# A change to a kernel

A Trainium2 kernel in Tile. Each change is traced through the code before it is run; then its result is given, and at the end why.

## The inputs

From the reference program:

~~~python
D_MODEL = 1024
BATCH = 1
SEQ = 1024
DEPTH = 2
CHUNK = 64
Q_BLOCK = 128
EPS = 1e-6
ROPE_THETA = 10000.0
RET_HEADS = 4
RET_HEAD_DIM = 64
RET_WIDTH = RET_HEADS * RET_HEAD_DIM
MLA_HEADS = 8
MLA_NOPE = 64
MLA_ROPE = 32
MLA_V = 64
MLA_WIDTH = MLA_HEADS * MLA_V
MLA_Q_RANK = 256
MLA_KV_RANK = 128
GLA_HEADS = 4
GLA_DK = 32
GLA_DV = 64
GLA_KWIDTH = GLA_HEADS * GLA_DK
GLA_WIDTH = GLA_HEADS * GLA_DV
GLA_GATE_RANK = 16
GLA_TAU = 16.0
MIX_WIDTH = RET_WIDTH + MLA_WIDTH + GLA_WIDTH
RET_SPLIT = (RET_WIDTH, RET_WIDTH, RET_WIDTH, RET_WIDTH)
MLA_SPLIT = (MLA_Q_RANK, MLA_KV_RANK, MLA_ROPE, MLA_WIDTH)
GLA_SPLIT = (GLA_KWIDTH, GLA_KWIDTH, GLA_WIDTH, GLA_GATE_RANK, GLA_WIDTH)
IN_COLS = sum(RET_SPLIT) + sum(MLA_SPLIT) + sum(GLA_SPLIT)
kernel_name = "hybrid_retention_mla_gla_streaming_block"
_drawn_inputs = setup_inputs
def setup_inputs(seed: int = 0) -> dict:
    key = jax.random.key(seed)
    ks = jax.random.split(key, 16)
    f32 = jnp.float32
    def normal(k, shape, scale):
        return jax.random.normal(k, shape, f32) * scale
    def gain(k, shape):
        return 1.0 + 0.02 * jax.random.normal(k, shape, f32)
    x = normal(ks[0], (BATCH, SEQ, D_MODEL), 1.0)
    c = normal(ks[1], (BATCH, D_MODEL), 1.0)
    offset = jax.random.randint(ks[2], (BATCH, 1), 0, 4096, dtype=jnp.int32)
    positions = offset + jnp.arange(SEQ, dtype=jnp.int32)[None, :]
    norm_w = gain(ks[3], (DEPTH, D_MODEL))
    ada_w = normal(ks[4], (DEPTH, D_MODEL, 3 * D_MODEL), 0.5 * D_MODEL ** -0.5)
    ada_b = normal(ks[5], (DEPTH, 3 * D_MODEL), 0.02)
    w_in = normal(ks[6], (DEPTH, D_MODEL, IN_COLS), D_MODEL ** -0.5)
    mla_q_norm = gain(ks[7], (DEPTH, MLA_Q_RANK))
    w_uq = normal(ks[8], (DEPTH, MLA_Q_RANK, MLA_HEADS * (MLA_NOPE + MLA_ROPE)), MLA_Q_RANK ** -0.5)
    mla_kv_norm = gain(ks[9], (DEPTH, MLA_KV_RANK))
    w_ukv = normal(ks[10], (DEPTH, MLA_KV_RANK, MLA_HEADS * (MLA_NOPE + MLA_V)), MLA_KV_RANK ** -0.5)
    gla_w_g2 = normal(ks[11], (DEPTH, GLA_GATE_RANK, GLA_KWIDTH), GLA_GATE_RANK ** -0.5)
    gla_b_g2 = normal(ks[12], (DEPTH, GLA_KWIDTH), 0.02)
    gla_norm = gain(ks[13], (DEPTH, GLA_DV))
    w_out = normal(ks[14], (DEPTH, MIX_WIDTH, D_MODEL), MIX_WIDTH ** -0.5)
    final_norm = gain(ks[15], (D_MODEL,))
    return {"x": x, "c": c, "positions": positions, "norm_w": norm_w, "ada_w": ada_w,
            "ada_b": ada_b, "w_in": w_in, "mla_q_norm": mla_q_norm, "w_uq": w_uq,
            "mla_kv_norm": mla_kv_norm, "w_ukv": w_ukv, "gla_w_g2": gla_w_g2,
            "gla_b_g2": gla_b_g2, "gla_norm": gla_norm, "w_out": w_out,
            "final_norm": final_norm}
def setup_inputs(seed=0):
    import zlib
    import numpy as np
    out = dict(_drawn_inputs(seed))
    spreads = {}
    factors = {'norm_w': 7.575,
     'ada_b': 2.802,
     'mla_q_norm': 8.0,
     'w_uq': 2.831,
     'mla_kv_norm': 8.0,
     'gla_b_g2': 8.0,
     'gla_norm': 8.0,
     'final_norm': 2.865}
    for name, (base, spread) in spreads.items():
        noise = np.random.default_rng([zlib.crc32(name.encode()), seed]).standard_normal(out[name].shape)
        drawn = base * np.exp(spread * noise) if base else spread * noise
        out[name] = jnp.asarray(drawn.astype(out[name].dtype))
    for name, factor in factors.items():
        out[name] = (out[name] * factor).astype(out[name].dtype)
    return out
~~~

## The kernel

This version passes the check below. Parts that the changes do not touch are left out, as marked.

~~~python
import numpy as np
import concourse.bass as bass
from concourse import mybir
F32 = mybir.dt.float32
F32R = mybir.dt.float32r
I32 = mybir.dt.int32
AF = mybir.ActivationFunctionType
ALU = mybir.AluOpType
AX = mybir.AxisListType
S = 1024
D = 1024
DEPTH = 2
KT = D // 128
EPS = 1e-6
RH, RD = 4, 64
MH, NOPE, ROPE, MV = 8, 64, 32, 64
GH, GDK, GDV = 4, 32, 64
CHUNK = 64
# ... lines 19 to 26 stand in the diff
def _mtiles():
    t = {}
    halves = np.arange(RH)[:, None] * RD + np.arange(32)[None, :]
    for n, o in (("rq", RQ), ("rk", RK)):
# ... lines 31 to 41 left out
    pt = -np.ones(128, np.int64)
# ... lines 43 to 47 left out
MT = _mtiles()
MIDX = {n: i for i, n in enumerate(MT)}
def _constants():
    i = np.arange(128)
    lg = np.log1p(-np.exp2(-5.0 - np.arange(RH)))
    same = (i[:, None] // CHUNK) == (i[None, :] // CHUNK)
# ... lines 54 to 57 left out
    qw = np.stack([np.exp(lg[2 * a + i // 64][:, None] * (i[None, :] + 1.0)) for a in range(2)], 1)
    sg = np.stack([np.exp(lg[2 * a + i // 64] * 128.0) for a in range(2)], 1)
    bd = (i[:, None] // GDK == (np.arange(256)[None, :] // GDV)).astype(np.float64)
    hm = (i[:, None] // GDK == np.arange(GH)[None, :]).astype(np.float64)
# ... lines 62 to 75 stand in the diff
        off[n] = (o, a.shape[1])
        o += a.shape[1]
        cols.append(a.astype(np.float32))
# ... lines 79 to 93 stand in the diff
        cols = MT[n]
        ok = cols >= 0
        wp[:, :, m * 128 + np.nonzero(ok)[0]] = w_in[:, :, cols[ok]]
    A["wi"] = wp.reshape(L, KT, 128, len(MT), 128).transpose(0, 3, 2, 1, 4).reshape(L, len(MT), 128, 1024)
    wv = np.stack([w_in[:, :, RV:RV + 256], w_in[:, :, GV:GV + 256]], 1)
    A["wv"] = wv.reshape(L, 2, 2, 4, 128, 256).transpose(0, 1, 2, 4, 3, 5).reshape(L, 2, 2, 128, 1024)
    A["wo"] = w_out.reshape(L, KT, 128, KT, 128).transpose(0, 3, 2, 1, 4).reshape(L, KT, 128, 1024)
# ... lines 101 to 111 stand in the diff
    def col(v):
# ... lines 113 to 126 stand in the diff
    def __init__(self, tc, A, dbg=None):
        self.tc, self.nc, self.A = tc, tc.nc, A
        self.dbg = dbg or (lambda *a: None)
        self.n = 0
        self.lab = ""
    def nm(self, b):
        self.n += 1
        return f"{self.lab}{b}_{self.n}"
    def sl(self, shape=(128, 1024), dt=F32, name="s"):
        return self.sp.tile(list(shape), dt, tag="s", name=self.nm(name))
    def pt(self, shape=(128, 512), dt=F32, name="p"):
        return self.pp.tile(list(shape), dt, tag="p", name=self.nm(name))
    def sm(self, shape, name="sm", dt=F32):
        return self.smp.tile(list(shape), dt, tag=f"sm{int(np.prod(shape[1:]))}", name=self.nm(name))
    def ps(self, tag="mm", shape=(128, 512)):
        return self.psp[tag].tile(list(shape), F32, tag=tag, name=self.nm("ps" + tag))
# ... lines 143 to 158 left out
    def cst(self, n):
        o, w = COFF[n]
        return self.c[:, o:o + w]
    def vcol(self, n, i):
        o = VO[n] + i
# ... lines 164 to 195 stand in the diff
        c3 = float(np.float32(two_pi - c1 - c2))
        magic = 12582912.0
# ... lines 198 to 205 stand in the diff
                nc.vector.scalar_tensor_tensor(ang, kk, -cc, ang, ALU.mult, ALU.add)
            nc.vector.tensor_scalar(ang, ang, 3.1415925, -3.1415925, ALU.min, ALU.max)
            s, h, co = self.sl(name="sin"), self.sl(name="hs"), self.sl(name="cos")
            nc.scalar.activation(s, ang, AF.Sin)
# ... lines 210 to 225 left out
    def logsig(self, out, z, t):
        nc = self.nc
        nc.vector.scalar_tensor_tensor(t, z, -1.0, z, ALU.mult, ALU.min)
        nc.scalar.activation(t, t, AF.Exp)
        nc.scalar.activation(t, t, AF.Ln, bias=1.0)
        nc.vector.scalar_tensor_tensor(out, z, 0.0, t, ALU.min, ALU.subtract)
    def silu(self, out, z, t, u, eng=None):
        nc = self.nc
        self.logsig(u, z, t)
        nc.scalar.activation(u, u, AF.Exp)
        (eng or nc.vector).tensor_tensor(out, z, u, ALU.mult)
# ... lines 237 to 241 left out
        nc.scalar.activation(y, y, AF.Exp, scale=-0.5)
# ... lines 243 to 246 left out
    def split(self, hi, lo, src, eng=None):
        nc = self.nc
        nc.scalar.copy(hi, src)
        (eng or nc.gpsimd).tensor_tensor(lo, src, hi.bitcast(F32), ALU.subtract)
    def move(self, out, in_):
# ... lines 252 to 258 stand in the diff
        self.split(hi[:, :w], lo[:, :w], st[:, :w])
        return hi, lo
    def mm3(self, ps, lh, ll, rh, rl, start, stop):
        mm = self.nc.tensor.matmul
# ... lines 263 to 296 stand in the diff
        if k == 0:
            self.ssq = self.pt(name="ssq")
            nc.scalar.activation(self.ssq, xs, AF.Square)
# ... lines 300 to 303 left out
    def rstd_half(self):
        self.lab = "rstd_"
        ps = self.ps()
        self.nc.tensor.matmul(ps, self.ones, self.ssq, start=True, stop=True)
        y, t = self.pt(name="rstd"), self.pt(name="rt")
        self.rstd(y, ps, float(D), t)
        return y
    def make_h(self, l, hf, y):
        self.lab = "mkh_"
# ... lines 313 to 319 stand in the diff
            nc.vector.scalar_tensor_tensor(g[:, 1, :], t, b, g[:, 0, :].bitcast(F32), ALU.add, ALU.subtract)
            self.h[k][hf] = g
    def proj(self, l, name, evict):
        self.lab = f"p{name}_"
        wh, wl = self.load_w(self.A["wi"][l, MIDX[name]])
        for hf in range(2):
            ps = self.ps()
            for k in range(KT):
                g = self.h[k][hf]
                cs = slice(128 * k, 128 * k + 128)
                self.mm3(ps, wh[:, cs], wl[:, cs], g[:, 0, :], g[:, 1, :], k == 0, k == KT - 1)
            evict(hf, ps)
    def proj_copy(self, l, name, scale=1.0, out=None):
        t = out if out is not None else self.sl(name=name)
        def ev(hf, ps):
            self.nc.scalar.activation(t[:, 512 * hf:512 * hf + 512], ps, AF.Copy, scale=scale)
        self.proj(l, name, ev)
        return t
    def proj_v(self, l, j):
        self.lab = "pv_"
        nc = self.nc
        w = [self.load_w(self.A["wv"][l, j, a]) for a in range(2)]
        out = [self.sl((128, 4, 256), name="v") for _ in range(2)]
        for t in range(8):
            ps = self.ps()
            for k in range(KT):
                g = self.h[k][t // 4]
                ts = slice(128 * (t % 4), 128 * (t % 4) + 128)
                cs = slice(256 * (k % 4), 256 * (k % 4) + 256)
                wh, wl = w[k // 4]
                self.mm3(ps[:, :256], g[:, 0, ts], g[:, 1, ts], wh[:, cs], wl[:, cs], k == 0, k == KT - 1)
# ... lines 351 to 359 stand in the diff
        co, si = tab
        a, b = self.sl(name="ra"), self.sl(name="rb")
# ... lines 362 to 378 left out
    def ret_prep(self, l):
# ... lines 380 to 382 left out
        for n in ("rq", "rk"):
# ... lines 384 to 386 left out
            res.append(self.ret_heads(x1, x2))
        return res[0], res[1], v
    def ret_core(self, q, k, v):
        self.lab = "retc_"
# ... lines 391 to 402 stand in the diff
        for i in range(2):
            for a in range(2):
                nc.gpsimd.memset(st[i][a], 0.0)
        out = [self.sl((128, 4, 256), name="ro") for _ in range(2)]
        for t in range(8):
            ts = slice(128 * t, 128 * t + 128)
# ... lines 409 to 417 left out
            o = self.ps()
            for h in range(4):
# ... lines 420 to 427 stand in the diff
                kt = self.ps()
                for a in range(2):
                    nc.tensor.transpose(kt[:, 128 * a:128 * a + 128], k[a][:, ts], self.cst("ident"))
                ks = self.pt((128, 256), name="rks")
# ... lines 432 to 449 left out
    def head_norm(self, o):
        self.lab = "hnorm_"
        nc = self.nc
        for hf in range(2):
            v = o[hf].rearrange("p t (h e) -> p (t h) e", e=64)
            sq = self.sl((128, 16, 64), name="hsq")
            nc.scalar.activation(sq, v, AF.Square)
            ss, y, t = self.sm([128, 16]), self.sm([128, 16]), self.sm([128, 16])
            nc.vector.tensor_reduce(ss, sq, AX.X, ALU.add)
            self.rstd(y, ss, 64.0, t)
            nc.gpsimd.tensor_tensor(v, v, y.unsqueeze(2).to_broadcast([128, 16, 64]), ALU.mult)
    def head_out(self, o, mixed, w=None):
        self.lab = "hout_"
        nc = self.nc
        for hf in range(2):
            for a in range(2):
                ps = self.ps()
                for tt in range(4):
                    nc.tensor.transpose(ps[:, 128 * tt:128 * tt + 128], o[hf][:, tt, 128 * a:128 * a + 128],
                                        self.cst("ident"))
                m = mixed[a][:, 512 * hf:512 * hf + 512]
                if w is None:
                    nc.vector.tensor_tensor(m, ps, m, ALU.mult)
                else:
                    nc.vector.scalar_tensor_tensor(m, ps, w, m, ALU.mult, ALU.mult)
# ... lines 475 to 518 stand in the diff
        mm = nc.tensor.matmul
        out = [self.sl((128, 4, 256), name="go") for _ in range(2)]
        at = [self.pt((128, 4, 128), name="gat") for _ in range(2)]
# ... lines 522 to 527 left out
        for t in range(8):
            ts = slice(128 * t, 128 * t + 128)
# ... lines 530 to 539 left out
            nc.tensor.transpose(kt[:, :128], kl[:, ts], self.cst("ident"))
            ks = self.pt((128, 128), name="gks")
            nc.scalar.copy(ks, kt[:, :128])
            for h in range(4):
                mm(o[:, 64 * h:64 * h + 64], a[:, h, :], vt[:, 64 * h:64 * h + 64], start=(h == 0), stop=False,
                   skip_group_check=True)
            for cc in range(2):
                ch = 2 * t + cc
# ... lines 548 to 553 left out
                mm(u[:, :256], ks[r, :], vt[r, :], start=True, stop=True)
                um = self.gs.tile([128, 256], F32, tag="gum", name=self.nm("gum"), bufs=2)
                nc.vector.tensor_tensor(um, u[:, :256], self.cst("bd"), ALU.mult)
# ... lines 557 to 563 stand in the diff
        return out
    def lat_norm(self, tiles, wname, wi, d):
        self.lab = "latn_"
        nc = self.nc
        res = [[None, None] for _ in tiles]
        for hf in range(2):
            hs = slice(512 * hf, 512 * hf + 512)
            ss = self.pt(name="lss")
            nc.scalar.activation(ss, tiles[0][:, hs], AF.Square)
            if len(tiles) == 2:
                s2 = self.pt(name="lsq")
# ... lines 575 to 587 left out
    def mla_prep(self, l):
        mq = [self.proj_copy(l, f"mq{i}") for i in range(2)]
        mkv = self.proj_copy(l, "mkv")
        ql = self.lat_norm(mq, "qn", 2 * l, 256)
# ... lines 592 to 621 stand in the diff
        nc.vector.tensor_tensor(a[0:48, :], pt[0:48, :], co[0:48, :], ALU.mult)
        nc.gpsimd.tensor_tensor(b[0:16, :], pt[32:48, :], si[32:48, :], ALU.mult)
        nc.gpsimd.tensor_tensor(b[32:48, :], pt[0:16, :], si[0:16, :], ALU.mult)
        nc.vector.tensor_tensor(a[0:16, :], a[0:16, :], b[0:16, :], ALU.subtract)
        nc.vector.tensor_tensor(a[32:48, :], a[32:48, :], b[32:48, :], ALU.add)
# ... lines 627 to 638 stand in the diff
        self.lab = "mv_"
        nc = self.nc
        wh, wl = self.ukv
        cs = slice(512 + 256 * g, 768 + 256 * g)
        vs = {}
        for pr in range(2):
            for hf in range(2):
                vh = self.sl((128, 4, 192), F32R, "vh")
                vl = self.sl((128, 4, 192), F32R, "vl")
# ... lines 648 to 650 left out
        for t in range(8):
            ps = self.ps()
            gt = kvl[t // 4]
            ts = slice(128 * (t % 4), 128 * (t % 4) + 128)
            self.mm3(ps[:, :256], gt[:, 0, ts], gt[:, 1, ts], wh[:, cs], wl[:, cs], True, True)
            for pr in range(2):
                vh, vl = vs[pr, t // 4]
                src = ps[:, 128 * pr:128 * pr + 128].rearrange("p (a e) -> p a e", a=2)
                hv = vh[:, t % 4, :].rearrange("p (a e) -> p a e", a=3)[:, 0::2, :]
                lv = vl[:, t % 4, :].rearrange("p (a e) -> p a e", a=3)[:, 0::2, :]
# ... lines 661 to 667 stand in the diff
        for n in ("q", "k"):
            for hf in range(2):
# ... lines 670 to 696 stand in the diff
            n = 128 * (i + 1)
            for j in range((n + 511) // 512):
                w = min(512, n - 512 * j)
                ps = self.ps()
                nc.tensor.matmul(ps[:, :w], st["qh"][0:96, 128 * i:128 * i + 128],
                                 st["kh"][0:96, 512 * j:512 * j + w], start=True, stop=True)
                last = 512 * j + w == n
                c = w - 64 if last else w
                nc.vector.tensor_reduce(mx[:, i, j:j + 1], ps[:, :c], AX.X, ALU.max)
                if last:
                    nc.vector.tensor_reduce(mx[64:128, i, 2:3], ps[64:128, c:w], AX.X, ALU.max)
# ... lines 708 to 723 stand in the diff
        for hf in range(2):
            acc = self.ps("acc")
            nj = 4 * hf + 4
            for j in range(nj):
                q0 = max(128 * j, 512 * hf)
                w = 512 * (hf + 1) - q0
                qs, ks = slice(q0, q0 + w), slice(128 * j, 128 * j + 128)
                s = self.ps("s")
                mm(s[:, :w], st["kh"][0:97, ks], st["qh"][0:97, qs], start=True, stop=False)
                mm(s[:, :w], st["kh"][0:96, ks], st["ql"][0:96, qs], start=False, stop=False)
# ... lines 734 to 787 stand in the diff
        gran = [[None, None] for _ in range(KT)]
# ... lines 789 to 795 stand in the diff
            t = self.sl(name="x")
            nc.sync.dma_start(t, src[k])
            self.x.append(t)
        self.h = [[None, None] for _ in range(KT)]
        for hf in range(2):
            hs = slice(512 * hf, 512 * hf + 512)
            for m in range(KT):
                self.lab = f"wo{hf}_"
                wh, wl = self.load_w(A["wo"][l, m])
                ps = self.ps()
                for i, k in enumerate(order):
# ... lines 807 to 813 stand in the diff
            if l + 1 < DEPTH:
                self.make_h(l + 1, hf, y)
                if hf == 1:
                    for k in range(KT):
                        nc.sync.dma_start(self.xd[k], self.x[k])
            else:
                for k in range(KT):
                    o = self.pt(name="fo")
                    nc.vector.scalar_tensor_tensor(o, self.x[k][:, hs], self.vcol("fin", k), y, ALU.mult, ALU.mult)
# ... lines 823 to 867 stand in the diff
    import concourse.tile as tile
    from concourse.bass_utils import run_bass_kernel_spmd
    arrays = host_layout(**{k: np.asarray(v) for k, v in inputs.items()})
    nc = bacc.Bacc("TRN2", target_bir_lowering=False, num_devices=1)
    A = {n: nc.dram_tensor(n, a.shape, mybir.dt.from_np(a.dtype), kind="ExternalInput").ap()
         for n, a in arrays.items()}
    A["out"] = nc.dram_tensor("out_0_dram", (KT, 128, S), F32, kind="ExternalOutput").ap()
# ... lines 875 to 879 left out
~~~

## The check

Each version is built for the chip and then run in the instruction-level simulator with its race detector on. The run must end, and the outputs must be finite and agree with the reference within bounds. A version can fail by a data race, a semaphore race, a deadlock, NaN or inf, wrong values, a read of memory that it has not written, or a refusal by the build. The simulator fills memory that was never written with NaN and refuses most reads of bytes that still belong to an earlier tile. Tile gives a tile its slot at its first write; tiles of one tag take their slots in the order in which the code first writes them, while other ready work may be reordered; a deadlock over slots is found when the kernel is built.

## Change 1, to the kernel above

~~~diff
--- before.py
+++ after.py
@@ -19,8 +19,8 @@
 ATT_SCALE = float((NOPE + ROPE) ** -0.5)
 NEG = -3.0e38
 TABLES = "natural_log_exp_and_others"
-NS = 34
-NP = 11
+NS = 30
+NP = 16
 RQ, RK, RV, RZ = 0, 256, 512, 768
 MQ, MKV, MKR, MZ = 1024, 1280, 1408, 1440
 GQ, GK, GV, GG, GZ = 1952, 2080, 2208, 2464, 2480
@@ -62,14 +62,12 @@
     inv = np.stack([10000.0 ** (-(i % 32) / 32.0), 10000.0 ** (-(i % 16) / 16.0)], 1)
     parts = {
         "ident": np.eye(128),
-        "nident": -np.eye(128),
         "dec": dec.reshape(128, -1),
         "kw": np.repeat(kw, RD, axis=1),
         "qw": qw.reshape(128, -1),
         "sg": sg,
         "bd": bd,
         "hm": hm,
-        "inv": inv,
     }
     off, o, cols = {}, 0, []
     for n, a in parts.items():
@@ -79,15 +77,14 @@
     past = same & (i[:, None] <= i[None, :])
     fut = same & (i[:, None] > i[None, :])
     msk = np.concatenate([past, fut], 1).astype(np.int32)
-    return np.ascontiguousarray(np.concatenate(cols, 1)), off, np.ascontiguousarray(msk)
-CST, COFF, MSK = _constants()
+    return np.ascontiguousarray(np.concatenate(cols, 1)), off, np.ascontiguousarray(msk), inv.astype(np.float32)
+CST, COFF, MSK, INV = _constants()
 def host_layout(x, c, positions, norm_w, ada_w, ada_b, w_in, mla_q_norm, w_uq, mla_kv_norm,
                 w_ukv, gla_w_g2, gla_b_g2, gla_norm, w_out, final_norm):
     A = {}
     f = np.float32
     L = DEPTH
     A["xT"] = x[0].T.reshape(KT, 128, S)
-    A["cT"] = c[0].reshape(KT, 128).T
     A["pos"] = np.broadcast_to(positions.astype(np.int32, copy=False).reshape(1, S), (128, S))
     wp = np.zeros((L, D, len(MT) * 128), f)
     for n, m in MIDX.items():
@@ -101,11 +98,11 @@
     uq = w_uq.reshape(L, 256, MH, 96)
     uqp = np.concatenate([uq[..., :64].reshape(L, 256, 512), uq[..., 64:80].reshape(L, 256, 128),
                           uq[..., 80:96].reshape(L, 256, 128)], -1)
-    A["wuq"] = uqp.reshape(L, 2, 128, 2, 3, 128).transpose(0, 3, 2, 4, 1, 5).reshape(L, 2, 128, 768)
+    uqp = uqp.reshape(L, 2, 128, 6, 128).transpose(0, 2, 3, 1, 4).reshape(L, 128, 1536)
+    A["wuqn"], A["wuqr"] = uqp[:, :, :1024], uqp[:, :, 1024:]
     ukv = w_ukv.reshape(L, 128, MH, 128)
     A["wukv"] = np.concatenate([ukv[..., :64].reshape(L, 128, 512), ukv[..., 64:].reshape(L, 128, 512)], -1)
-    A["aw"] = ada_w.reshape(L, KT, 128, 6, 512).transpose(0, 3, 2, 1, 4).reshape(L, 6, 4, 128, 1024) \
-        if False else ada_w.reshape(L, 4, 2, 128, 6, 512).transpose(0, 4, 1, 3, 2, 5).reshape(L, 6, 4, 128, 1024)
+    A["aw"] = ada_w.reshape(L, 4, 2, 128, 6, 512).transpose(0, 4, 1, 3, 2, 5).reshape(L, 6, 4, 128, 1024)
     g2 = np.zeros((L, 128, 128), f)
     g2[:, 64:80] = gla_w_g2
     A["wg2"] = g2
@@ -113,14 +110,15 @@
         return v.reshape(v.shape[0], -1, 128).transpose(2, 0, 1).reshape(128, -1)
     A["vec"] = np.concatenate([
         col(norm_w), col(ada_b), col(mla_q_norm), col(mla_kv_norm), col(gla_b_g2),
-        np.concatenate([gla_norm, gla_norm], 1).T, final_norm.reshape(KT, 128).T], 1)
+        np.concatenate([gla_norm, gla_norm], 1).T, final_norm.reshape(KT, 128).T, INV,
+        c[0].reshape(KT, 128).T], 1)
     A["cst"] = CST
     A["msk"] = MSK
     return {k: np.ascontiguousarray(v) for k, v in A.items()}
 VO = {}
 _o = 0
 for _n, _w in (("normw", DEPTH * 8), ("adab", DEPTH * 24), ("qn", DEPTH * 2), ("kvn", DEPTH),
-               ("gb2", DEPTH), ("gln", DEPTH), ("fin", 8)):
+               ("gb2", DEPTH), ("gln", DEPTH), ("fin", 8), ("inv", 2), ("c", 8)):
     VO[_n] = _o
     _o += _w
 class Builder:
@@ -164,32 +162,30 @@
         return self.vec[:, o:o + 1]
     def setup(self):
         nc, A = self.nc, self.A
+        self.pos_i = self.sl(dt=I32, name="posi")
+        nc.sync.dma_start(self.pos_i, A["pos"])
+        self.vec = self.cp.tile([128, A["vec"].shape[1]], F32, name="vec")
+        nc.sync.dma_start(self.vec, A["vec"])
         self.x = []
         for k in range(KT):
             t = self.sl(name="x")
             nc.sync.dma_start(t, A["xT"][k])
             self.x.append(t)
-        self.vec = self.cp.tile([128, A["vec"].shape[1]], F32, name="vec")
-        nc.scalar.dma_start(self.vec, A["vec"])
-        cT = self.cp.tile([128, KT], F32, name="cT")
-        nc.scalar.dma_start(cT, A["cT"])
         self.c = self.cp.tile([128, CST.shape[1]], F32, name="cst")
-        nc.scalar.dma_start(self.c, A["cst"])
         self.msk = self.cp.tile([128, 256], I32, name="msk")
-        nc.scalar.dma_start(self.msk, A["msk"])
         self.ones = self.cp.tile([128, 128], F32, name="ones")
+        self.reset = self.cp.tile([128, 8, CHUNK], F32, name="reset")
+        nc.gpsimd.memset(self.reset, 1.0)
+        nc.gpsimd.memset(self.reset[:, :, 0:1], 0.0)
         nc.vector.memset(self.ones, 1.0)
-        self.epsb = self.cp.tile([128, 1], F32, name="epsb")
-        nc.vector.memset(self.epsb, EPS)
         self.silc = self.cp.tile([128, KT], F32, name="silc")
-        self.silu(self.silc, cT, self.sm([128, KT]), self.sm([128, KT]))
+        o = VO["c"]
+        self.silu(self.silc, self.vec[:, o:o + KT], self.sm([128, KT]), self.sm([128, KT]))
     def trig(self):
         self.lab = "trig_"
         nc, A = self.nc, self.A
-        pos_i = self.sl(dt=I32, name="posi")
-        nc.scalar.dma_start(pos_i, A["pos"])
         pos = self.sl(name="pos")
-        nc.vector.tensor_copy(pos, pos_i)
+        nc.vector.tensor_copy(pos, self.pos_i)
         two_pi = 2.0 * np.pi
         c1 = 6.28125
         c2 = float(np.float32(np.round((two_pi - c1) * 2 ** 19) / 2 ** 19))
@@ -198,8 +194,7 @@
         self.tab = {}
         for j, n in enumerate(("r", "m")):
             ang, kk = self.sl(name="ang"), self.sl(name="kk")
-            o = COFF["inv"][0]
-            nc.vector.tensor_scalar(ang, pos, self.c[:, o + j:o + j + 1], None, ALU.mult)
+            nc.vector.tensor_scalar(ang, pos, self.vcol("inv", j), None, ALU.mult)
             nc.vector.tensor_scalar(kk, ang, float(1.0 / two_pi), magic, ALU.mult, ALU.add)
             nc.vector.tensor_scalar(kk, kk, magic, None, ALU.subtract)
             for cc in (c1, c2, c3):
@@ -252,7 +247,7 @@
         self.nc.sync.dma_start(out.bitcast(F32), in_.bitcast(F32))
     def load_w(self, ap, w=1024):
         nc = self.nc
-        st = self.wp.tile([128, 1024], F32, tag="wst", name=self.nm("wst"), bufs=2)
+        st = self.wp.tile([128, 1024], F32, tag="wst", name=self.nm("wst"))
         nc.sync.dma_start(st[:, :w], ap)
         hi = self.wp.tile([128, 1024], F32R, tag="wh", name=self.nm("wh"))
         lo = self.wp.tile([128, 1024], F32R, tag="wl", name=self.nm("wl"))
@@ -263,34 +258,31 @@
         mm(ps, lh, rh, start=start, stop=False)
         mm(ps, lh, rl, start=False, stop=False)
         mm(ps, ll, rh, start=False, stop=stop)
-    def ada(self, l, chunks, tag_big=False):
+    def ada(self, l, ch):
+        nc, A = self.nc, self.A
         self.lab = "ada_"
-        nc, A = self.nc, self.A
-        for ch in chunks:
-            acc = self.pt(name="ada")
-            for kp in range(4):
-                if tag_big:
-                    st = self.sl(name="aw")
-                else:
-                    st = self.wp.tile([128, 1024], F32, tag="wst", name=self.nm("aw"), bufs=2)
-                nc.sync.dma_start(st, A["aw"][l, ch, kp])
-                for j in range(2):
-                    k = 2 * kp + j
-                    w = st[:, 512 * j:512 * (j + 1)]
-                    if k == 0:
-                        nc.vector.tensor_scalar(acc, w, self.silc[:, 0:1], None, ALU.mult)
-                    else:
-                        nc.vector.scalar_tensor_tensor(acc, w, self.silc[:, k:k + 1], acc, ALU.mult, ALU.add)
-            ps = self.ps()
-            for j in range(4):
-                nc.tensor.matmul(ps[:, j:j + 1], acc[:, 128 * j:128 * (j + 1)], self.ones[:, 0:1],
-                                 start=True, stop=True)
-            o = VO["adab"] + 24 * l + 4 * ch
-            nc.vector.tensor_tensor(self.mod[l][:, 4 * ch:4 * ch + 4], ps[:, 0:4], self.vec[:, o:o + 4], ALU.add)
-    def ada_fin(self, l):
-        o = VO["normw"] + 8 * l
-        self.nc.vector.scalar_tensor_tensor(self.mod[l][:, 8:16], self.mod[l][:, 8:16], 1.0,
-                                            self.vec[:, o:o + 8], ALU.add, ALU.mult)
+        acc = self.gs.tile([128, 512], F32, tag="ada", name=self.nm("acc"), bufs=1)
+        for k in range(KT):
+            if k % 2 == 0:
+                st = self.wp.tile([128, 1024], F32, tag="wst", name=self.nm("aw"))
+                nc.sync.dma_start(st, A["aw"][l, ch, k // 2])
+            w = st[:, 512 * (k % 2):512 * (k % 2) + 512]
+            if k == 0:
+                nc.vector.tensor_scalar(acc, w, self.silc[:, 0:1], None, ALU.mult)
+            else:
+                nc.vector.scalar_tensor_tensor(acc, w, self.silc[:, k:k + 1], acc, ALU.mult, ALU.add)
+        ps = self.ps()
+        for j in range(4):
+            nc.tensor.matmul(ps[:, j:j + 1], acc[:, 128 * j:128 * (j + 1)], self.ones[:, 0:1],
+                             start=True, stop=True)
+        o = VO["adab"] + 24 * l + 4 * ch
+        m = self.mod[l][ch]
+        nc.vector.tensor_tensor(m, ps[:, 0:4], self.vec[:, o:o + 4], ALU.add)
+        if ch in (2, 3):
+            o = VO["normw"] + 8 * l + 4 * (ch - 2)
+            nc.vector.scalar_tensor_tensor(m, m, 1.0, self.vec[:, o:o + 4], ALU.add, ALU.mult)
+    def modcol(self, l, i):
+        return self.mod[l][i // 4][:, i % 4:i % 4 + 1]
     def sumsq_add(self, k, hf):
         nc = self.nc
         xs = self.x[k][:, 512 * hf:512 * hf + 512]
@@ -313,7 +305,7 @@
         nc = self.nc
         for k in range(KT):
             t = self.pt(name="ht")
-            a, b = self.mod[l][:, 8 + k:9 + k], self.mod[l][:, k:k + 1]
+            a, b = self.modcol(l, 8 + k), self.modcol(l, k)
             nc.vector.scalar_tensor_tensor(t, self.x[k][:, 512 * hf:512 * hf + 512], a, y, ALU.mult, ALU.mult)
             g = self.sl((128, 2, 512), F32R, "h")
             nc.scalar.activation(g[:, 0, :], t, AF.Identity, bias=b)
@@ -351,9 +343,12 @@
             nc.scalar.copy(out[t // 4][:, t % 4, :], ps[:, :256])
         return out
     def proj_silu(self, l, name):
-        z = self.proj_copy(l, name)
-        t, u = self.sl(name="zt"), self.sl(name="zu")
-        self.silu(z, z, t, u, self.nc.gpsimd)
+        z = self.sl(name=name)
+        def ev(hf, ps):
+            v = z[:, 512 * hf:512 * hf + 512]
+            self.nc.scalar.copy(v, ps)
+            self.silu(v, v, self.pt(name="zt"), self.pt(name="zu"), self.nc.gpsimd)
+        self.proj(l, name, ev)
         return z
     def rope(self, x1, x2, tab):
         nc = self.nc
@@ -391,12 +386,6 @@
         nc = self.nc
         mm = nc.tensor.matmul
         qw = self.cst("qw").rearrange("p (a i) -> p a i", a=2)
-        qs = []
-        for a in range(2):
-            t = self.sl((128, 8, 128), name="qs")
-            nc.gpsimd.tensor_tensor(t, q[a].rearrange("p (t i) -> p t i", t=8),
-                                    qw[:, a:a + 1, :].to_broadcast([128, 8, 128]), ALU.mult)
-            qs.append(t)
         dec = self.cst("dec").rearrange("p (h i) -> p h i", h=4)
         st = [[self.cp.tile([128, 128], F32, tag=f"rst{i}{a}", name=self.nm("rst")) for a in range(2)]
               for i in range(2)]
@@ -420,8 +409,11 @@
                 mm(o[:, 64 * h:64 * h + 64], am[:, h, :], vt[:, 64 * h:64 * h + 64],
                    start=(h == 0), stop=(t == 0 and h == 3), skip_group_check=True)
             if t > 0:
+                qs = self.pt((128, 2, 128), name="rqs")
                 for a in range(2):
-                    mm(o[:, 128 * a:128 * a + 128], qs[a][:, t, :], st[t % 2][a], start=False, stop=(a == 1),
+                    nc.gpsimd.tensor_tensor(qs[:, a, :], q[a][:, ts], qw[:, a, :], ALU.mult)
+                for a in range(2):
+                    mm(o[:, 128 * a:128 * a + 128], qs[:, a, :], st[t % 2][a], start=False, stop=(a == 1),
                        skip_group_check=True)
             nc.scalar.copy(out[t // 4][:, t % 4, :], o[:, :256])
             if t < 7:
@@ -475,44 +467,43 @@
     def gla_prep(self, l):
         self.lab = "glap_"
         nc = self.nc
-        v = self.proj_v(l, 1)
-        self.ptile = self.proj_copy(l, "pt")
-        q = self.proj_copy(l, "gq")
-        k = self.proj_copy(l, "gk", scale=float(GDK ** -0.5))
+        q, k = [], []
+        def evict(to, scale):
+            def ev(hf, ps):
+                t = self.pt(name="gqk")
+                nc.scalar.activation(t, ps, AF.Copy, scale=scale)
+                to.append(t)
+            return ev
         wg = self.pt((128, 128), name="wg2")
         nc.sync.dma_start(wg, self.A["wg2"][l])
-        z = self.sl(name="gz")
-        for hf in range(2):
+        self.proj(l, "gq", evict(q, 1.0))
+        self.proj(l, "gk", evict(k, float(GDK ** -0.5)))
+        self.lab = "glap_"
+        qp, qn, kp, kn, kl = [self.sl(name="g" + n) for n in ("qp", "qn", "kp", "kn", "kl")]
+        ea = self.gs.tile([128, 16], F32, tag="gea", name=self.nm("gea"), bufs=1)
+        inv = 1.0 / 16.0
+        for hf in range(2):
+            hs = slice(512 * hf, 512 * hf + 512)
             ps = self.ps()
-            hs = slice(512 * hf, 512 * hf + 512)
             nc.tensor.matmul(ps, wg, self.ptile[:, hs], start=True, stop=True)
-            nc.scalar.activation(z[:, hs], ps, AF.Identity, bias=self.vcol("gb2", l))
-        t = self.sl(name="gt")
-        self.logsig(z, z, t)
-        one = self.sl(name="gone")
-        nc.gpsimd.memset(one, 1.0)
-        nc.gpsimd.memset(one.rearrange("p (c j) -> p c j", j=CHUNK)[:, :, 0:1], 0.0)
-        cum = t
-        nc.vector.tensor_tensor_scan(cum, one, z, 0.0, ALU.mult, ALU.add)
-        self.dbg("cum", cum)
-        c3 = cum.rearrange("p (c j) -> p c j", j=CHUNK)
-        inv = 1.0 / 16.0
-        ep, en, el = one, z, self.sl(name="gel")
-        nc.scalar.activation(ep, cum, AF.Exp, scale=inv)
-        nc.scalar.activation(en, cum, AF.Exp, scale=-inv)
-        nc.vector.tensor_tensor(el.rearrange("p (c j) -> p c j", j=CHUNK),
-                                c3[:, :, CHUNK - 1:CHUNK].to_broadcast([128, 16, CHUNK]), c3, ALU.subtract)
-        nc.scalar.activation(el, el, AF.Exp, scale=inv)
-        ea = self.gs.tile([128, 16], F32, tag="gea", name=self.nm("gea"), bufs=1)
-        nc.scalar.activation(ea, c3[:, :, CHUNK - 1], AF.Exp, scale=inv)
-        kl, kn, kp = el, t, self.sl(name="gkp")
-        nc.gpsimd.tensor_tensor(kl, k, el, ALU.mult)
-        nc.vector.tensor_tensor(kp, k, ep, ALU.mult)
-        nc.vector.tensor_tensor(kn, k, en, ALU.mult)
-        qp, qn = ep, en
-        nc.vector.tensor_tensor(qp, q, ep, ALU.mult)
-        nc.gpsimd.tensor_tensor(qn, q, en, ALU.mult)
-        return qp, qn, kp, kn, kl, ea, v
+            z, cum, el = self.pt(name="gz"), self.pt(name="gt"), self.pt(name="gel")
+            nc.scalar.activation(z, ps, AF.Identity, bias=self.vcol("gb2", l))
+            self.logsig(z, z, cum)
+            nc.vector.tensor_tensor_scan(cum, self.reset.rearrange("p c j -> p (c j)"), z, 0.0, ALU.mult, ALU.add)
+            c3 = cum.rearrange("p (c j) -> p c j", j=CHUNK)
+            nc.vector.tensor_tensor(el.rearrange("p (c j) -> p c j", j=CHUNK),
+                                    c3[:, :, CHUNK - 1:CHUNK].to_broadcast([128, 8, CHUNK]), c3, ALU.subtract)
+            nc.scalar.activation(ea[:, 8 * hf:8 * hf + 8], c3[:, :, CHUNK - 1], AF.Exp, scale=inv)
+            nc.scalar.activation(el, el, AF.Exp, scale=inv)
+            ep, en = z, cum
+            nc.scalar.activation(ep, cum, AF.Exp, scale=inv)
+            nc.scalar.activation(en, cum, AF.Exp, scale=-inv)
+            nc.gpsimd.tensor_tensor(kl[:, hs], k[hf], el, ALU.mult)
+            nc.vector.tensor_tensor(qp[:, hs], q[hf], ep, ALU.mult)
+            nc.vector.tensor_tensor(kn[:, hs], k[hf], en, ALU.mult)
+            nc.vector.tensor_tensor(kp[:, hs], k[hf], ep, ALU.mult)
+            nc.gpsimd.tensor_tensor(qn[:, hs], q[hf], en, ALU.mult)
+        return qp, qn, kp, kn, kl, ea
     def gla_core(self, qp, qn, kp, kn, kl, ea, v):
         self.lab = "glac_"
         nc = self.nc
@@ -557,7 +548,7 @@
                 if ch == 0:
                     s = um
                 else:
-                    s2 = self.gs.tile([128, 256], F32, tag="gst", name=self.nm("gst"), bufs=3)
+                    s2 = self.gs.tile([128, 256], F32, tag="gst", name=self.nm("gst"), bufs=2)
                     nc.vector.scalar_tensor_tensor(s2, s, ea[:, ch:ch + 1], um, ALU.mult, ALU.add)
                     s = s2
             nc.scalar.copy(out[t // 4][:, t % 4, :], o[:, :256])
@@ -592,30 +583,31 @@
         kvl = self.lat_norm([mkv], "kvn", l, 128)[0]
         return ql, kvl
     def mla_weights(self, l):
-        self.uq = [self.load_w(self.A["wuq"][l, a], 768) for a in range(2)]
+        self.uq = self.load_w(self.A["wuqn"][l])
         self.ukv = self.load_w(self.A["wukv"][l])
-    def uq_mtile(self, ql, m, hf, ps):
-        wh, wl = self.uq[m // 3]
+    def uq_mtile(self, w, ql, m, hf, ps):
+        wh, wl = w
         for k in range(2):
-            o = (m % 3) * 256 + 128 * k
+            o = m * 256 + 128 * k
             g = ql[k][hf]
             self.mm3(ps, wh[:, o:o + 128], wl[:, o:o + 128], g[:, 0, :], g[:, 1, :], k == 0, k == 1)
-    def mla_rope(self, ql):
+    def mla_rope(self, l, ql):
         self.lab = "mrope_"
         nc = self.nc
         tab = self.load_tab("m")
+        w = self.load_w(self.A["wuqr"][l], 512)
         x = [self.sl(name="qx") for _ in range(2)]
         for i in range(2):
             for hf in range(2):
                 ps = self.ps()
-                self.uq_mtile(ql, 4 + i, hf, ps)
+                self.uq_mtile(w, ql, i, hf, ps)
                 nc.scalar.copy(x[i][:, 512 * hf:512 * hf + 512], ps)
         self.rope(x[0], x[1], tab)
-        self.qr = []
         for i in range(2):
             hi, lo = self.sl(dt=F32R, name="qrh"), self.sl(dt=F32R, name="qrl")
             self.split(hi, lo, x[i])
-            self.qr.append((hi, lo))
+            for j, t in enumerate((hi, lo)):
+                nc.sync.dma_start(self.qr[l][i, j], t.bitcast(F32))
         pt = self.ptile
         co, si = tab
         a, b = self.sl(name="ka"), self.sl(name="kb")
@@ -627,12 +619,15 @@
         hi, lo = self.sl(dt=F32R, name="krh"), self.sl(dt=F32R, name="krl")
         for r in (slice(0, 16), slice(32, 48)):
             self.split(hi[r, :], lo[r, :], a[r, :])
+            for j, t in enumerate((hi, lo)):
+                nc.sync.dma_start(self.kr[l][j, r.start // 2:r.start // 2 + 16], t[r, :].bitcast(F32))
+    def mla_stacks(self, l):
+        nc = self.nc
         self.stk = []
-        for par in range(2):
+        for i in range(3):
             st = {n: self.sl(dt=F32R, name="stk" + n) for n in ("qh", "ql", "kh", "kl")}
-            for n, t in (("kh", hi), ("kl", lo)):
-                self.move(st[n][64:80, :], t[0:16, :])
-                self.move(st[n][80:96, :], t[32:48, :])
+            for j, n in enumerate(("kh", "kl")):
+                nc.sync.dma_start(st[n][64:96, :].bitcast(F32), self.kr[l][j])
             nc.vector.tensor_copy(st["kh"][96:97, :], self.ones[96:97, 0:1].to_broadcast([1, S]))
             self.stk.append(st)
     def mla_v(self, kvl, g):
@@ -661,7 +656,7 @@
                 nc.scalar.copy(hv, src)
                 nc.vector.tensor_tensor(lv, src, hv.bitcast(F32), ALU.subtract)
         return vs
-    def mla_stack(self, ql, kvl, pr):
+    def mla_stack(self, l, ql, kvl, pr):
         self.lab = "mstk_"
         nc = self.nc
         wh, wl = self.ukv
@@ -670,27 +665,27 @@
                 hs = slice(512 * hf, 512 * hf + 512)
                 ps = self.ps()
                 if n == "q":
-                    self.uq_mtile(ql, pr, hf, ps)
+                    self.uq_mtile(self.uq, ql, pr, hf, ps)
                 else:
                     g = kvl[hf]
                     cs = slice(128 * pr, 128 * pr + 128)
                     self.mm3(ps, wh[:, cs], wl[:, cs], g[:, 0, :], g[:, 1, :], True, True)
                 for par in range(2):
-                    st = self.stk[par]
+                    st = self.stk[(2 * pr + par) % 3]
                     src = ps[64 * par:64 * par + 64, :]
                     hi, lo = st[n + "h"][0:64, hs], st[n + "l"][0:64, hs]
                     nc.scalar.copy(hi, src)
                     nc.vector.tensor_tensor(lo, src, hi.bitcast(F32), ALU.subtract)
-        for par in range(2):
-            h = 2 * pr + par
-            st = self.stk[par]
+        for h in (2 * pr, 2 * pr + 1):
+            st = self.stk[h % 3]
             for i in range(2):
                 for j, n in enumerate(("qh", "ql")):
-                    self.move(st[n][64 + 16 * i:80 + 16 * i, :], self.qr[i][j][16 * h:16 * h + 16, :])
-    def mla_max(self, par):
+                    nc.sync.dma_start(st[n][64 + 16 * i:80 + 16 * i, :].bitcast(F32),
+                                      self.qr[l][i, j, 16 * h:16 * h + 16, :])
+    def mla_max(self, h):
         self.lab = "mmax_"
         nc = self.nc
-        st = self.stk[par]
+        st = self.stk[h % 3]
         mx = self.smp.tile([128, 8, 4], F32, tag="mx", name=self.nm("mx"), bufs=2)
         nc.gpsimd.memset(mx, NEG)
         for i in range(8):
@@ -708,16 +703,16 @@
         m8 = self.sm([128, 8])
         nc.vector.tensor_reduce(m8, mx, AX.X, ALU.max)
         ps = self.ps()
-        nc.tensor.matmul(ps[0:8, 0:128], m8, self.cst("nident"), start=True, stop=True)
+        nc.tensor.matmul(ps[0:8, 0:128], m8, self.cst("ident"), start=True, stop=True)
         mr = self.smp.tile([8, 128], F32R, tag="mr", name=self.nm("mr"), bufs=2)
-        nc.scalar.copy(mr, ps[0:8, 0:128])
+        nc.scalar.activation(mr, ps[0:8, 0:128], AF.Copy, scale=-1.0)
         nc.sync.dma_start(st["qh"][96:97, :].bitcast(F32).rearrange("p (a b) -> p a b", a=8),
                           mr.bitcast(F32))
-    def mla_head(self, h, vs, den, num):
+    def mla_head(self, h, vs, mixed):
         self.lab = "mhead_"
         nc = self.nc
         par = h % 2
-        st = self.stk[par]
+        st = self.stk[h % 3]
         mm = nc.tensor.matmul
         nr = slice(64 * par, 64 * par + 64)
         dr = slice(64 - 64 * par, 128 - 64 * par)
@@ -734,54 +729,45 @@
                 mm(s[:, :w], st["kl"][0:96, ks], st["qh"][0:96, qs], start=False, stop=True)
                 p, ph, pl = self.pt(name="pf"), self.pt(dt=F32R, name="ph"), self.pt(dt=F32R, name="pl")
                 if 128 * j >= 512 * hf:
+                    nc.gpsimd.memset(p[64:128, 0:64], 0.0)
                     nc.scalar.activation(p[0:64, 0:64], s[0:64, 0:64], AF.Exp, scale=ATT_SCALE)
                     nc.scalar.activation(p[:, 64:w], s[:, 64:w], AF.Exp, scale=ATT_SCALE)
-                    nc.vector.memset(p[64:128, 0:64], 0.0)
+                    nc.vector.tensor_copy(ph[:, :w], p[:, :w])
+                    nc.gpsimd.tensor_tensor(pl[:, :w], p[:, :w], ph[:, :w].bitcast(F32), ALU.subtract)
                 else:
-                    nc.scalar.activation(p[:, :w], s[:, :w], AF.Exp, scale=ATT_SCALE)
-                nc.vector.tensor_copy(ph[:, :w], p[:, :w])
-                nc.gpsimd.tensor_tensor(pl[:, :w], p[:, :w], ph[:, :w].bitcast(F32), ALU.subtract)
+                    nc.scalar.activation(p, s, AF.Exp, scale=ATT_SCALE)
+                    nc.scalar.activation(ph, s, AF.Exp, scale=ATT_SCALE)
+                    nc.vector.tensor_tensor(pl, p, ph.bitcast(F32), ALU.subtract)
                 vh, vl = vs[(h // 2) % 2, j // 4]
                 c = slice(64 * par, 64 * par + 128)
                 o = acc[:, q0 - 512 * hf:512]
                 mm(o, vh[:, j % 4, c], ph[:, :w], start=(j == 0), stop=False, skip_group_check=True)
-                mm(o, vh[:, j % 4, c], pl[:, :w], start=False, stop=False, skip_group_check=True)
-                mm(o, vl[:, j % 4, c], ph[:, :w], start=False, stop=(j == nj - 1), skip_group_check=True)
-            nc.scalar.copy(den[hf][nr, :], acc[dr, :])
-            nc.scalar.copy(num[hf][nr, :], acc[nr, :])
-    def mla_finish(self, den, num, mixed):
-        self.lab = "mfin_"
-        nc = self.nc
-        for hf in range(2):
-            m = mixed[:, 512 * hf:512 * hf + 512]
-            r = self.pt(name="rec")
-            nc.scalar.activation(r, den[hf], AF.Ln)
+                mm(o, vl[:, j % 4, c], ph[:, :w], start=False, stop=False, skip_group_check=True)
+                mm(o, vh[:, j % 4, c], pl[:, :w], start=False, stop=(j == nj - 1), skip_group_check=True)
+            m = mixed[nr, 512 * hf:512 * hf + 512]
+            r, t = self.pt(name="rec"), self.pt(name="rct")
+            r, t = r[nr, :], t[nr, :]
+            nc.scalar.activation(r, acc[dr, :], AF.Ln)
             nc.scalar.activation(r, r, AF.Exp, scale=-1.0)
-            nc.gpsimd.tensor_tensor(num[hf], num[hf], m, ALU.mult)
-            nc.vector.tensor_tensor(den[hf], den[hf], r, ALU.mult)
-            nc.vector.tensor_scalar(den[hf], den[hf], -1.0, 2.0, ALU.mult, ALU.add)
-            nc.vector.tensor_tensor(den[hf], den[hf], r, ALU.mult)
-            nc.vector.tensor_tensor(m, num[hf], den[hf], ALU.mult)
+            nc.vector.tensor_tensor(t, acc[dr, :], r, ALU.mult)
+            nc.vector.scalar_tensor_tensor(m, acc[nr, :], -1.0, m, ALU.mult, ALU.mult)
+            nc.vector.scalar_tensor_tensor(t, t, 2.0, r, ALU.subtract, ALU.mult)
+            nc.gpsimd.tensor_tensor(m, m, t, ALU.mult)
     def mla(self, l, ql, kvl, mixed):
         self.mla_weights(l)
-        self.mla_rope(ql)
+        self.mla_stacks(l)
+        self.mla_stack(l, ql, kvl, 0)
+        self.mla_max(0)
         vs = self.mla_v(kvl, 0)
-        self.mla_stack(ql, kvl, 0)
-        self.mla_max(0)
-        for pr in range(4):
-            den = [self.pt(name="den") for _ in range(2)]
-            num = [self.pt(name="num") for _ in range(2)]
-            self.mla_max(1)
-            self.mla_head(2 * pr, vs, den, num)
-            if pr < 3:
-                pass
-            self.mla_head(2 * pr + 1, vs, den, num)
-            self.mla_finish(den, num, mixed[pr])
-            if pr < 3:
-                if pr == 1:
-                    vs = self.mla_v(kvl, 1)
-                self.mla_stack(ql, kvl, pr + 1)
-                self.mla_max(0)
+        self.mla_max(1)
+        for h in range(MH):
+            if h == 4:
+                vs = self.mla_v(kvl, 1)
+            self.mla_head(h, vs, mixed[h // 2])
+            if h % 2 == 0 and h < 6:
+                self.mla_stack(l, ql, kvl, h // 2 + 1)
+            if h + 2 < MH:
+                self.mla_max(h + 2)
     def out_proj(self, l, mixed, src):
         nc, A = self.nc, self.A
         order = [0, 1, 6, 7, 2, 3, 4, 5]
@@ -789,7 +775,13 @@
         for hf in range(2):
             for k in order:
                 g = self.sl((128, 2, 512), F32R, "mx")
-                self.split(g[:, 0, :], g[:, 1, :], mixed[k][:, 512 * hf:512 * hf + 512])
+                src_t = mixed[k]
+                if src_t is None:
+                    src_t = self.pt(name="mxr")
+                    nc.sync.dma_start(src_t, self.md[l][k, :, 512 * hf:512 * hf + 512])
+                else:
+                    src_t = src_t[:, 512 * hf:512 * hf + 512]
+                self.split(g[:, 0, :], g[:, 1, :], src_t)
                 gran[k][hf] = g
         self.x = []
         for k in range(KT):
@@ -807,7 +799,7 @@
                     g = gran[k][hf]
                     cs = slice(128 * k, 128 * k + 128)
                     self.mm3(ps, wh[:, cs], wl[:, cs], g[:, 0, :], g[:, 1, :], i == 0, i == KT - 1)
-                nc.vector.scalar_tensor_tensor(self.x[m][:, hs], ps, self.mod[l][:, 16 + m:17 + m],
+                nc.vector.scalar_tensor_tensor(self.x[m][:, hs], ps, self.modcol(l, 16 + m),
                                                self.x[m][:, hs], ALU.mult, ALU.add)
                 self.sumsq_add(m, hf)
             y = self.rstd_half()
@@ -823,45 +815,54 @@
                     nc.sync.dma_start(A["out"][k, :, hs], o)
     def body(self):
         nc, A = self.nc, self.A
+        dram = lambda shape, n: [self.dp.tile(shape, F32, name=f"{n}{l}") for l in range(DEPTH)]
+        self.mod = [[self.cp.tile([128, 4], F32, name=f"mod{l}{c}") for c in range(6)] for l in range(DEPTH)]
+        self.xd = self.dp.tile([KT, 128, S], F32, name="xd")
+        self.qr = dram([2, 2, 128, S], "qr")
+        self.kr = dram([2, 32, S], "kr")
+        self.md = dram([KT, 128, S], "md")
         self.setup()
-        self.mod = [self.cp.tile([128, 24], F32, name=f"mod{l}") for l in range(DEPTH)]
-        self.xd = self.dp.tile([KT, 128, S], F32, name="xd")
-        self.ada(0, range(4), True)
-        self.ada_fin(0)
+        self.trig()
         self.h = [[None, None] for _ in range(KT)]
         ys = []
         for hf in range(2):
             for k in range(KT):
                 self.sumsq_add(k, hf)
             ys.append(self.rstd_half())
+        for ch in (0, 2, 1, 3):
+            self.ada(0, ch)
+        nc.sync.dma_start(self.c, A["cst"])
+        nc.sync.dma_start(self.msk, A["msk"])
         for hf in range(2):
             self.make_h(0, hf, ys[hf])
-        self.trig()
-        self.dbg("h", self.h)
         for l in range(DEPTH):
             rq, rk, rv = self.ret_prep(l)
+            gv = self.proj_v(l, 1)
+            self.ptile = self.proj_copy(l, "pt")
+            ro = self.ret_core(rq, rk, rv)
             gargs = self.gla_prep(l)
-            ro = self.ret_core(rq, rk, rv)
-            self.dbg(f"ro{l}", ro)
+            self.head_norm(ro)
+            go = self.gla_core(*gargs, gv)
+            ql, kvl = self.mla_prep(l)
             mixed = [None] * 8
             for i in range(2):
                 mixed[i] = self.proj_silu(l, f"rz{i}")
-            go = self.gla_core(*gargs)
-            self.dbg(f"go{l}", go)
+            self.ada(l, 4)
+            self.head_out(ro, mixed[0:2])
+            self.head_norm(go)
             for i in range(2):
                 mixed[6 + i] = self.proj_silu(l, f"gz{i}")
-            self.head_norm(ro)
-            self.head_out(ro, mixed[0:2])
-            self.head_norm(go)
-            ql, kvl = self.mla_prep(l)
+            self.ada(l, 5)
             self.head_out(go, mixed[6:8], self.vcol("gln", l))
+            for k in (0, 1, 6, 7):
+                nc.sync.dma_start(self.md[l][k], mixed[k])
+                mixed[k] = None
+            self.mla_rope(l, ql)
             for i in range(4):
                 mixed[2 + i] = self.proj_silu(l, f"mz{i}")
-            self.ada(l, range(4, 6))
+                if l + 1 < DEPTH:
+                    self.ada(l + 1, i)
             self.mla(l, ql, kvl, mixed[2:6])
-            if l + 1 < DEPTH:
-                self.ada(l + 1, range(4))
-                self.ada_fin(l + 1)
             self.out_proj(l, mixed, A["xT"] if l == 0 else self.xd)
 def kernel(**inputs):
     import concourse.bacc as bacc
~~~

### Trace

**Step 1. The hunks.**
- `NS` 34→30 (tag `s`, 4096 B), `NP` 11→16 (tag `p`, 2048 B).
- `nident` and `inv` leave `cst`. `INV` and `c` join `vec`, with `VO` entries.
- `wuq` becomes `wuqn` [128,1024] and `wuqr` [128,512].
- `setup` drops `cT` and `epsb`, adds `reset` and `pos_i`; the `c` and `msk` DMAs move to `body`.
- `wst` takes the pool's default bufs. `ada` does one chunk into `gs` tag `ada`; `mod` becomes six [128,4] tiles per layer.
- `proj_silu` and `gla_prep` work by halves in `p` tiles. `ret_core` builds `rqs` per step. `gst` bufs 3→2.
- `mla_rope` writes `qr`, `kr` to DRAM; three stacks are indexed `h % 3`; `mla_head` finishes its own division.
- `out_proj` reloads four mixed tiles from `md`. `body` is reordered.

**Step 2. New constants.** Widths before `inv` are 16+48+4+2+2+2+8 = 82, so `inv` is 82..83 and `c` 84..91; the concatenation in `vec` ends `INV, c[0].reshape(KT, 128).T`. Same order. `trig` now reads `vcol("inv", j)`, so its printed lines no longer need `cst`, which arrives after the first `ada` calls. Later users (`ret_core`, transposes) are traced after `nc.sync.dma_start(self.c, A["cst"])`.

**Step 3. Does anything still read `epsb`?** The body of `rstd` is partly left out. No printed line reads `epsb`, so nothing follows from this.

**Step 4. `ada` indices.** `modcol(l, 8+k)` is chunk 2 or 3, which takes `+1` and `normw` at offset `4*(ch-2)`. `modcol(l, k)` is chunk 0 or 1; `modcol(l, 16+m)` is chunk 4 or 5. Layer 0 runs 0,2,1,3 before `make_h`; layer 1 runs `ada(l + 1, i)` for i=0..3 in the `mz` loop; 4 and 5 run each layer before `out_proj`. With `ada` at bufs=1, the next first write waits only for the preceding matmuls. All are written before use.

**Step 5. Slots of tag `s`, can 30 deadlock?** Start: `pos_i`, 8 `x`, `pos`, and five visible trig tiles, 15. `make_h`: 8+16 = 24 at most. After `ret_prep`: h16 + q2 + k2 + v2 = 22; `gv` 24, `ptile` 25, `ro` 27. After `ret_core`: 21; `gla_prep` adds 5 = 26; `head_norm` 27; `go` 28. After `gla_core`: h16+ptile+ro2+go2 = 21. `mla_prep`: mq2+mkv1+ql4 (if the unseen results are one tile per half) = 28, ending at 27. `rz` makes 29; `head_out` frees `ro`, 27; `gz` 29; then `go` and the four mixed leave, 23. `mla_rope`: table 2, `qx` 2, `ra`/`rb` 2 = 29; the later pairs replace dead ones. `mz` loop: 22+4 = 26, then `h` dies: 10.

**Step 6. The tightest point.** In `mla`: ql4 + kvl2 + mixed4 + stacks 12 + `vs` 2·2·2 = 8 gives exactly 30. At h=4 the new `vs` needs 8 slots; the last readers of the old ones are in head 3, traced earlier. So it fits with none spare. `out_proj`: mixed4 + gran16 = 20, plus x8 after mixed dies = 24; each half's `h` replaces that half's dead granules.

**Step 7. Tag `p`.** `gla_prep` holds 4 `gqk`, `wg2`, and three work tiles: 8. `mla_head` needs three per trip and two at the end. Nothing printed nears 16.

**Step 8. Weight pool.** The old `mla_weights` held three `wh` tiles at once, so the default bufs is at least 3. Now at most two are held across `mla`.

**Step 9. SBUF bytes, with default bufs 3 assumed.** `s` 122880, `p` 32768, weights 3·3·4096 = 36864: 192512. `gs`: gum 2048, gst 2048, gea 64, ada 2048 = 6208. Constants: cst 1414·4 = 5656, msk 1024, ones 512, reset 2048, vec 368, silc 32, mod about 384, `rst` 2048 = 12072. Sum 210792. `mx` and `mr` 1280 give 212072, plus the `sm` tags, whose bufs are unseen. About 208 KiB is 212992. By the same count the old version is about 670 B smaller and fits. Close, but no printed number exceeds the limit; the total cannot be formed exactly.

**Step 10. Stack rotation.** Head 0 reads stack 0; then `mla_stack(…,1)` writes heads 2, 3 into stacks 2, 0. Head 1 reads stack 1; `mla_max(3)` uses stack 0. Head 2 reads stack 2, then pair 2 writes 4→1, 5→2, both finished. Head 4 reads 1, then pair 3 writes 6→0, 7→1; head 3 was done with 0. Rows 64:96 of `kh`, `kl` and the ones row stay. Every head's row 96 is written by its own `mla_max` before it.

**Step 11. DRAM detours.** `kr` rows: `r.start // 2` gives 0 and 16, so rows 0..31 land in 64:96 in the old order. `qr[l][i, j, 16*h:…]` matches 128 rows. `md[l][k]` is written whole after `head_out` and read by half. Each is a Tile tile, like `xd`, so Tile orders the read after the write with a semaphore, which the Trainium skill's DMA page demands between dependent DMAs.

**Step 12. uq layout.** The transpose gives [p][m][k][128], so `m*256 + 128*k` addresses both; `wuqr` needs m=0,1, ending at 512, the loaded width.

**Step 13. `gla_prep` values.** `reset` is 8 chunks of 64 with zero at each start, 512 in all, so halves are independent. `ea`, `el` and `ep` read `cum` before `en` overwrites it, an order that access tracking keeps. `gst` at 2: `s2` needs only its predecessor, and the tile before that has only earlier printed readers.

**Step 14. `mla_head` ending.** t = (den·r − 2)·r, m = −num·m, and the product is num·m·(2 − den·r)·r: the sign is right. Is `tensor_tensor(t, acc[dr, :], r, …)` legal with starts 64 apart? The Trainium skill's VectorE page restricts two SBUF inputs and allows one PSUM input; here one is PSUM. `lo, src, hi` in `mla_stack` with par=1 already pairs PSUM 64 with SBUF 0. GpSimd touches only `m`, `t`, `p` and `pl`, all SBUF.

**Step 15. Probabilities.** Off the diagonal w=512, so the full-tile `p`, `s`, `ph` are all written. On it, memset and two Exp calls cover all of `p[:, :w]`. The negated maximum now comes from `scale=-1.0` on an identity product, the same value.

**Step 16. Weighing.** No certain fault appears. The riskiest new access is the reuse of three stacks and 30 slots, closed by `st = self.stk[h % 3]` with the call order in `mla` and the exact count 30. What remains is SBUF space and the unseen `rstd`, either of which would be a refusal by the build. A pass is expected.

Verdict before the run: it passes the check (chance of passing: 77 in 100).

### Result

The version passed the check.

## Why change 1 passed

A near version deadlocked:

~~~text
DeadlockException: Deadlock detected!
Tile mmax_mx_709_3588 (needed by I-3589, InstMemset from kernel.py::688) is waiting for a slot of tag 'mx' of pool 'smp' (bufs=2); all of that tag's slots are held by mmax_mx_603_3166, mmax_mx_635_3299.
Tile pmz0_wh_525_2708 (needed by I-2710, InstTensorCopy from kernel.py::243) is waiting for a slot of tag 'wh' of pool 'wp' (bufs=3); all of that tag's slots are held by hout_wh_497_2614, hout_wh_500_2620, hout_wh_503_2626.
Tile ada_aw_551_2883 (needed by I-2884, InstDMACopy from kernel.py::267) is waiting for a slot of tag 'wst' of pool 'wp' (bufs=3); all of that tag's slots are held by ada_aw_550_2879, pmz0_wst_524_2706, pmz1_wst_540_2804.
[cut]
~~~

From that version to this one (the hunks that bear on the fault; 2 others are left out):

~~~diff
--- before.py
+++ after.py
@@ -583,10 +584,10 @@
         return ql, kvl
     def mla_weights(self, l):
-        self.uq = [self.load_w(self.A["wuq"][l, a], 768) for a in range(2)]
+        self.uq = self.load_w(self.A["wuqn"][l])
         self.ukv = self.load_w(self.A["wukv"][l])
-    def uq_mtile(self, ql, m, hf, ps):
-        wh, wl = self.uq[m // 3]
+    def uq_mtile(self, w, ql, m, hf, ps):
+        wh, wl = w
         for k in range(2):
-            o = (m % 3) * 256 + 128 * k
+            o = m * 256 + 128 * k
             g = ql[k][hf]
             self.mm3(ps, wh[:, o:o + 128], wl[:, o:o + 128], g[:, 0, :], g[:, 1, :], k == 0, k == 1)
@@ -595,9 +596,10 @@
         nc = self.nc
         tab = self.load_tab("m")
+        w = self.load_w(self.A["wuqr"][l], 512)
         x = [self.sl(name="qx") for _ in range(2)]
         for i in range(2):
             for hf in range(2):
                 ps = self.ps()
-                self.uq_mtile(ql, 4 + i, hf, ps)
+                self.uq_mtile(w, ql, i, hf, ps)
                 nc.scalar.copy(x[i][:, 512 * hf:512 * hf + 512], ps)
         self.rope(x[0], x[1], tab)
@@ -753,4 +755,5 @@
             nc.gpsimd.tensor_tensor(m, m, t, ALU.mult)
     def mla(self, l, ql, kvl, mixed):
+        self.mla_weights(l)
         self.mla_stacks(l)
         self.mla_stack(l, ql, kvl, 0)
@@ -855,5 +858,4 @@
                 nc.sync.dma_start(self.md[l][k], mixed[k])
                 mixed[k] = None
-            self.mla_weights(l)
             self.mla_rope(l, ql)
             for i in range(4):
~~~

The easiest break is the three-slot `wh` ring (likewise `wl`) during the `mz` projections. The near version called `mla_weights` before `mla_rope`, with `self.uq = [self.load_w(...) for a in range(2)]` plus `ukv`: three tiles, all still needed by `mla_stack` and `mla_v` later. The message shows it: `pmz0_wh_525_2708` waits for a slot of `wh` (bufs=3), all held by `hout_wh_497_2614`, `hout_wh_500_2620`, `hout_wh_503_2626`. `load_w` sets no label, and the only loads between `head_out` and `mla_rope`'s own label are those of `mla_weights`, so these three carry the label left by `head_out`. Their last readers are `mla_stack` calls that stand in `mla` after the `mz` loop, and the PSUM tiles of tag `mm` that these calls write take their slots only after those of the blocked `mz` projection, which the code first writes earlier. The `wst` and `mx` lines are likely the same stall further on.

Here `mla_rope` loads its own short-lived `self.load_w(self.A["wuqr"][l], 512)`, so `self.mla_weights(l)` can stand at the top of `mla`, after the `mz` loop. It then holds two of three slots, and `mla` loads no other weight. Before change 1 the call also stood in `mla`, after the `mz` loop.

The deciding rule comes from the message and the task's slot order: a tile waits until a slot of its tag is free.

On a chip. No chip run of this version is shown, and a pass in the simulator leaves that open.

The trace in hindsight. The forecast was right. Step 8 came nearest: three `wh` tiles before, "at most two are held across `mla`" now; the message confirms bufs=3. It did not note that the call's place, after the `mz` loop, matters as much as the count, and step 16 named the stacks and the 30 `s` slots as the riskiest instead. Step 14 is false in one detail: in `mla_head` GpSimd also reads `ph`, in `nc.gpsimd.tensor_tensor(pl[:, :w], p[:, :w], ph[:, :w].bitcast(F32), ALU.subtract)`, which its list leaves out; `ph` is in SBUF too, so its conclusion stands. Recounted: 10+12+8 = 30 slots and about 212072 bytes before the `sm` tags both hold. Steps 3 and 9 left `rstd` and the `sm` bufs open, and step 5 assumed the table and latent tiles; the pass settles those for the build.

To carry over. When a change moves or splits long-lived weight loads, count the tiles of that tag held across every later load in program order, and, where they fill all of that tag's slots, check that the last readers of at least one of them do not depend on that load.
